# A change to a kernel

A Trainium2 kernel in Tile for eight cores. Each change is traced through the code before it is run; then its result is given, and at the end why.

## The inputs

From the reference program:

~~~python
D_MODEL = 1024
BATCH = 1
SEQ = 1024
DEPTH = 1
N_HEADS = 8
QK_NOPE_DIM = 64
QK_ROPE_DIM = 32
QK_DIM = QK_NOPE_DIM + QK_ROPE_DIM
V_DIM = 64
Q_LORA = 256
KV_LORA = 256
ROPE_THETA = 10000.0
Q_BLOCK = 128
F_GROUPS = 4
F_GROUP_DIM = 128
F_DIM = F_GROUPS * F_GROUP_DIM
N_BRANCH = 2
IN_DIM = Q_LORA + KV_LORA + QK_ROPE_DIM + F_DIM + N_BRANCH * D_MODEL
SPLITS = (Q_LORA, Q_LORA + KV_LORA, Q_LORA + KV_LORA + QK_ROPE_DIM, Q_LORA + KV_LORA + QK_ROPE_DIM + F_DIM)
PEER_HEADS = 8
PEER_NKEYS = 128
PEER_EXPERTS = PEER_NKEYS * PEER_NKEYS
PEER_QDIM = 256
PEER_HALF = PEER_QDIM // 2
PEER_TOPK = 16
PEER_CHUNK = 128
DN_ALPHA = (2.0 * DEPTH) ** 0.25
DN_BETA = (8.0 * DEPTH) ** -0.25
LN_EPS = 1e-5
RMS_EPS = 1e-6
kernel_name = "hybrid_mla_fnet_peer_deepnorm_encoder"
_drawn_inputs = setup_float32
def setup_float32(seed: int = 0) -> dict:
    key = jax.random.key(0)
    ks = jax.random.split(key, 24)
    f32 = jnp.float32
    def nrm(k, shape, scale):
        return jax.random.normal(k, shape, f32) * scale
    L = DEPTH
    return {
        'x': nrm(ks[0], (BATCH, SEQ, D_MODEL), 1.0),
        'ln0_g': 1.0 + nrm(ks[1], (D_MODEL,), 0.02),
        'ln0_b': nrm(ks[2], (D_MODEL,), 0.02),
        'w_in': nrm(ks[3], (L, D_MODEL, IN_DIM), D_MODEL ** -0.5),
        'b_in': nrm(ks[4], (L, IN_DIM), 0.02),
        'q_norm_g': 1.0 + nrm(ks[5], (L, Q_LORA), 0.02),
        'kv_norm_g': 1.0 + nrm(ks[6], (L, KV_LORA), 0.02),
        'w_uq': nrm(ks[7], (L, Q_LORA, N_HEADS * QK_DIM), Q_LORA ** -0.5),
        'w_uk': nrm(ks[8], (L, KV_LORA, N_HEADS * QK_NOPE_DIM), KV_LORA ** -0.5),
        'w_uv': nrm(ks[9], (L, KV_LORA, N_HEADS * V_DIM), DN_BETA * KV_LORA ** -0.5),
        'w_o_attn': nrm(ks[10], (L, N_HEADS * V_DIM, D_MODEL), (N_HEADS * V_DIM) ** -0.5),
        'w_fourier': nrm(ks[11], (L, F_DIM, D_MODEL), DN_BETA * F_DIM ** -0.5),
        'w_out': nrm(ks[12], (L, D_MODEL, D_MODEL), DN_BETA * D_MODEL ** -0.5),
        'b_out': nrm(ks[13], (L, D_MODEL), 0.02),
        'ln1_g': 1.0 + nrm(ks[14], (L, D_MODEL), 0.02),
        'ln1_b': nrm(ks[15], (L, D_MODEL), 0.02),
        'peer_w_q': nrm(ks[16], (L, D_MODEL, PEER_HEADS * PEER_QDIM), D_MODEL ** -0.5),
        'peer_keys': nrm(ks[17], (L, PEER_HEADS, 2, PEER_NKEYS, PEER_HALF), PEER_HALF ** -0.5),
        'peer_w_u': nrm(ks[18], (L, PEER_EXPERTS, D_MODEL), D_MODEL ** -0.5),
        'peer_w_v': nrm(ks[19], (L, PEER_EXPERTS, D_MODEL), DN_BETA),
        'ln2_g': 1.0 + nrm(ks[20], (L, D_MODEL), 0.02),
        'ln2_b': nrm(ks[21], (L, D_MODEL), 0.02),
    }
def setup_float32(seed=0):
    import zlib
    import numpy as np
    out = dict(_drawn_inputs(seed))
    spreads = {}
    factors = {'b_in': 3.416, 'q_norm_g': 8.0, 'kv_norm_g': 8.0, 'ln2_g': 2.958, 'ln2_b': 2.748}
    for name, (base, spread) in spreads.items():
        noise = np.random.default_rng([zlib.crc32(name.encode()), seed]).standard_normal(out[name].shape)
        drawn = base * np.exp(spread * noise) if base else spread * noise
        out[name] = __import__('jax').numpy.asarray(drawn.astype(out[name].dtype))
    for name, factor in factors.items():
        out[name] = (out[name] * factor).astype(out[name].dtype)
    return out
def setup_inputs():
    return {k: jnp.asarray(v).astype(jnp.bfloat16) for k, v in setup_float32(0).items()}
~~~

## The kernel

This version passes the check below. Parts that the changes do not touch are left out, as marked.

~~~python
import math
import ml_dtypes
import numpy as np
import concourse.bass as bass
import concourse.tile as tile
from concourse import mybir
from concourse.kernels.custom_comms.mesh import (
    tile_mesh_allgather_device,
    tile_mesh_alltoall_device,
    tile_mesh_reducescatter_device,
)
BF = mybir.dt.bfloat16
F32 = mybir.dt.float32
HF = mybir.dt.float16
I32 = mybir.dt.int32
ALU = mybir.AluOpType
ACT = mybir.ActivationFunctionType
AX = mybir.AxisListType
GROUPS = [list(range(8))]
WORLD = ("core_a", "core_b", "hbm")
ALPHA = 2.0 ** 0.25
LN_EPS = 1e-5
RMS_EPS = 1e-6
PAIRS = [(i, j) for i in range(16) for j in range(16) if (i + 1) * (j + 1) <= 16]
NC_ = len(PAIRS)
def input_shard_spec():
    return {
        "x": (None, WORLD, None),
        "peer_w_q": (None, None, WORLD),
        "peer_keys": (None, WORLD, None, None, None),
        "peer_w_u": (None, WORLD, None),
        "peer_w_v": (None, WORLD, None),
    }
# ... lines 34 to 52 left out
    identb = np.eye(128).astype(ml_dtypes.bfloat16)
    pos = np.arange(1024, dtype=np.float32)
# ... lines 55 to 61 left out
def kernel(tc, ins, outs):
# ... lines 63 to 65 left out
    t_dft = nc.inline_tensor(dft_s, name="tab_dft")
# ... lines 67 to 70 left out
    pid = nc.sync.partition_id()
    V, S, G, T = nc.vector, nc.scalar, nc.gpsimd, nc.tensor
    def rowb(name):
        ap = ins[name]
        ap = ap[0, :] if len(ap.shape) == 2 else ap[:]
        return ap.partition_broadcast(128)
    def after(dma, first):
        tc.add_manual_dep(dma.ins, first.ins.name,
                          mybir.DependencyInfo(mybir.DependencyClass.Sync, mybir.DependencyReason.DATA), reason="issue order")
# ... lines 80 to 82 left out
    ):
        def one(name):
            return psp.tile([128, 512], F32, name=name, tag="one", bufs=8)
        def oneh(name, dt=HF):
            return psp.tile([128, 1024], dt, name=name, tag="one", bufs=8)
        early_cm = tc.sbuf_pool(name="early", bufs=1)
        early = early_cm.__enter__()
        x_sb = early.tile([128, 1024], BF, name="x_sb", tag="x_sb")
        nc.sync.dma_start(x_sb[:], ins["x"][0, :, :])
        rows = early.tile([1, 2, 1024], BF, name="rows")
        rows2 = early.tile([1, 3, 1024], BF, name="rows2")
        b_in = early.tile([1, 3104], BF, name="b_in")
        qrow = early.tile([1, 512], BF, name="qrow")
        def row(dst, name):
            ap = ins[name]
            nc.scalar.dma_start(dst, ap[:, :] if len(ap.shape) == 2 else ap[:].unsqueeze(0))
        row(rows[:, 0, :], "ln0_g")
        row(rows[:, 1, :], "ln0_b")
        w_in = ins["w_in"][0].rearrange("(k p) c -> p k c", p=128)
        csm = per.tile([128, 7, 128], HF, name="csm")
        nc.sync.dma_start(csm[:], t_small[:, :].rearrange("p (a b) -> p a b", a=7))
        ident = csm[:, 0, :]
        wa = early.tile([128, 8, 1056], BF, name="wa", tag="RA", bufs=1)
        nc.sync.dma_start(wa[:, :, 256:544], w_in[:, :, 256:544])
        row(b_in[:], "b_in")
        row(qrow[:, 256:512], "kv_norm_g")
        row(qrow[:, 0:256], "q_norm_g")
        rp = early.tile([128, 64], F32, name="rp")
        nc.sync.dma_start(rp[:], t_rope[bass.ds(pid * 128, 128), :])
        w_uk = early.tile([128, 2, 512], BF, name="w_uk")
        nc.sync.dma_start(w_uk[:], ins["w_uk"][0].rearrange("(k p) c -> p k c", p=128))
        nc.sync.dma_start(wa[:, :, 0:256], w_in[:, :, 0:256])
        w_uv = early.tile([128, 2, 512], BF, name="w_uv")
        nc.sync.dma_start(w_uv[:], ins["w_uv"][0].rearrange("(k p) c -> p k c", p=128))
        w_uq = early.tile([128, 2, 768], BF, name="w_uq")
        nc.sync.dma_start(w_uq[:], ins["w_uq"][0].rearrange("(k p) c -> p k c", p=128))
        nc.sync.dma_start(wa[:, :, 544:1056], w_in[:, :, 544:1056])
        identb = per.tile([128, 128], BF, name="identb")
# ... lines 121 to 124 left out
        zt = early.tile([128, 512], HF, name="zt")
        G.memset(zt[:], 0.0)
        ones_row = per.tile([1, 128], BF, name="ones_row")
        V.memset(ones_row[:], 1.0)
        twos_row = per.tile([1, 128], BF, name="twos_row")
        V.memset(twos_row[:], 2.0)
        neghalf = per.tile([128, 1], F32, name="neghalf")
        V.memset(neghalf[:], -0.5)
        epst = per.tile([128, 1], F32, name="epst")
        V.memset(epst[:], LN_EPS)
        krp = early.tile([128, 128], HF, name="krp")
        G.memset(krp[:], 0.0)
        G.memset(krp[:, 96:97], 1.0)
        send_v = early.tile([128, 8, 65], HF, name="send_v")
        G.memset(send_v[:, :, 64:65], 1.0)
        def rstd_of(pool, var_ap, eps, name, mul=None):
            t1 = pool.tile([128, 1], F32, name=name + "_v", bufs=1)
            if mul is None:
                V.tensor_scalar(t1[:], var_ap, eps, None, ALU.add)
            else:
                V.tensor_scalar(t1[:], var_ap, mul, eps, ALU.mult, ALU.add)
            t2 = pool.tile([128, 1], F32, name=name + "_r", bufs=1)
            G.tensor_tensor(t2[:], t1[:], neghalf[:], ALU.pow)
            return t2
        def norm_stats(pool, src, name, p=slice(0, 128)):
            st = pool.tile([128, 2, 6], F32, name=name + "_st", bufs=1)
            V.bn_stats(st[p, 0, :], src[p, 0:512])
            V.bn_stats(st[p, 1, :], src[p, 512:1024])
            mv = pool.tile([128, 2], F32, name=name + "_mv", bufs=1)
            V.bn_aggr(mv[p], st[p].rearrange("p a b -> p (a b)"))
            return mv
        warm = one("warm")
        def warm_up(n):
            for _ in range(n):
                T.matmul(warm[:], zt[:, 0:128], zt[:], start=True, stop=True)
        warm_up(6)
        gb0 = [[one(f"gb0{i}{n}") for n in range(2)] for i in range(2)]
        for i in range(2):
            for n in range(2):
                T.matmul(gb0[i][n][:], ones_row[:], rows[:, i, n * 512:(n + 1) * 512], start=True, stop=True)
        warm_up(6)
        mv0 = norm_stats(early, x_sb, "ln0")
        rs0 = rstd_of(early, mv0[:, 1:2], LN_EPS, "ln0")
        t0 = early.tile([128, 1024], F32, name="t0", tag="f4", bufs=2)
        h_b = early.tile([128, 1024], HF, name="h_b", tag="h_b")
        hT = early.tile([128, 8, 128], HF, name="hT", tag="hT")
        for n in range(2):
            sl = slice(n * 512, (n + 1) * 512)
            V.scalar_tensor_tensor(t0[:, sl], x_sb[:, sl], mv0[:, 0:1], gb0[0][n][:], ALU.subtract, ALU.mult)
        for n in range(2):
            sl = slice(n * 512, (n + 1) * 512)
            V.scalar_tensor_tensor(h_b[:, sl], t0[:, sl], rs0[:], gb0[1][n][:], ALU.mult, ALU.add)
# ... lines 177 to 179 left out
            S.copy(hT[:, 4 * n:4 * n + 4].rearrange("p a b -> p (a b)"), pt[:, 0:512])
        p_qg = one("p_qg")
        T.matmul(p_qg[:], ones_row[:], qrow[:], start=True, stop=True)
        qg = early.tile([128, 512], BF, name="qg")
        S.copy(qg[:], p_qg[:])
        def proj(ps, w, c0, n, b0_):
            T.matmul(ps, ones_row[:], b_in[:, b0_:b0_ + n], start=True, stop=False)
            for k in range(8):
                T.matmul(ps, hT[:, k, :], w[:, k, c0:c0 + n], start=False, stop=(k == 7))
        send_k = early.tile([128, 8, 128], HF, name="send_k")
        KT = early.tile([128, 8, 1024], HF, name="KT")
        p_kv = one("p_kv")
        proj(p_kv[:, 0:288], wa, 256, 288, 256)
        p_cq = one("p_cq")
        proj(p_cq[:, 0:256], wa, 0, 256, 0)
        ss = early.tile([128, 2], F32, name="ss")
        sq = early.tile([128, 256], F32, name="sq", bufs=2)
        S.activation(sq[:], p_kv[:, 0:256], ACT.Square, accum_out=ss[:, 1:2])
        rkv = rstd_of(early, ss[:, 1:2], RMS_EPS, "rkv", mul=1.0 / 256)
        kr = early.tile([128, 32], F32, name="kr")
        V.tensor_copy(kr[:], p_kv[:, 256:288])
        ka = early.tile([128, 32], F32, name="ka")
        kb = early.tile([128, 32], F32, name="kb")
        V.tensor_tensor(ka[:], kr[:], rp[:, 0:32], ALU.mult)
        V.tensor_tensor(kb[:, 0:16], kr[:, 16:32], rp[:, 32:48], ALU.mult)
        V.tensor_tensor(kb[:, 16:32], kr[:, 0:16], rp[:, 48:64], ALU.mult)
        V.tensor_tensor(krp[:, 64:96], ka[:], kb[:], ALU.add)
        cn = early.tile([128, 512], HF, name="cn")
# ... lines 208 to 211 left out
        pt = oneh("cT_ps")
        T.transpose(pt[:, 0:128], cn[:, 256:384], ident)
        T.transpose(pt[:, 128:256], cn[:, 384:512], ident)
        cT = early.tile([128, 2, 128], HF, name="cT")
        V.tensor_copy(cT[:].rearrange("p a b -> p (a b)"), pt[:, 0:256])
        for i in range(2):
# ... lines 218 to 222 left out
            (V.tensor_copy if i else S.copy)(send_k[0:64, 4 * i:4 * i + 4, :].rearrange("p a b -> p (a b)"), pk[0:64, :])
        tile_mesh_allgather_device(tc, KT[:], send_k[:].rearrange("p a b -> p (a b)"), "R p f -> S p R f", replica_groups=GROUPS)
        pv = one("pv")
        for k in range(2):
            T.matmul(pv[:], cT[:, k, :], w_uv[:, k, :], start=(k == 0), stop=(k == 1))
        V.tensor_copy(send_v[:, :, 0:64], pv[:].rearrange("p (h v) -> p h v", h=8))
        p_z = one("p_z")
        proj(p_z[:], wa, 544, 512, 544)
        zs = early.tile([128, 512], HF, name="zs")
        S.copy(zs[:], p_z[:])
        VZ = early.tile([128, 8448], HF, name="VZ", tag="RA", bufs=1)
        Vt = VZ[:, 0:4160].rearrange("p (r f) -> p r f", r=8)
# ... lines 235 to 237 left out
        sq2 = early.tile([128, 256], F32, name="sq", bufs=2)
        S.activation(sq2[:], p_cq[:, 0:256], ACT.Square, accum_out=ss[:, 0:1])
        rq = rstd_of(early, ss[:, 0:1], RMS_EPS, "rq", mul=1.0 / 256)
        V.scalar_tensor_tensor(cn[:, 0:256], p_cq[:, 0:256], rq[:], qg[:, 0:256], ALU.mult, ALU.mult)
        ptc = oneh("ptc")
        T.transpose(ptc[:, 0:128], cn[:, 0:128], ident)
        T.transpose(ptc[:, 128:256], cn[:, 128:256], ident)
        cqT = early.tile([128, 2, 128], HF, name="cqT")
        V.tensor_copy(cqT[:].rearrange("p a b -> p (a b)"), ptc[:, 0:256])
        qs = early.tile([128, 8, 96], F32, name="qs", tag="f4", bufs=2)
        qsf = qs[:].rearrange("p a b -> p (a b)")
        for n0, n in ((0, 512), (512, 256)):
            p_q = one("p_q")
            for k in range(2):
                T.matmul(p_q[:, 0:n], cqT[:, k, :], w_uq[:, k, n0:n0 + n], start=(k == 0), stop=(k == 1))
            S.activation(qsf[:, n0:n0 + n], p_q[:, 0:n], ACT.Copy, scale=96.0 ** -0.5)
        qa = early.tile([128, 8, 97], HF, name="qa")
        V.tensor_copy(qa[:, :, 0:64], qs[:, :, 0:64])
        q1 = early.tile([128, 8, 32], F32, name="q1")
        q2 = early.tile([128, 8, 32], F32, name="q2")
# ... lines 258 to 261 left out
        QT = early.tile([97, 8, 128], HF, name="QT")
# ... lines 263 to 266 left out
        QT2 = early.tile([97, 8, 128], HF, name="QT2", tag="x_sb")
        oT_in = early.tile([128, 8, 64], HF, name="oT_in")
        mx = early.tile([128, 8, 2], F32, name="mx")
        dft = early.tile([128, 8, 256], HF, name="dft", tag="dft")
        wg = per.tile([128, 8, 2048], BF, name="wg", tag="W1")
        gt = early.tile([128, 2048], HF, name="gt")
        ha = early.tile([128, 1024], F32, name="ha")
        S.activation(ha[:], h_b[:], ACT.Copy, scale=ALPHA)
        def pass_a(h):
            first = None
            for n in range(2):
                pa = one("pa")
                mm = T.matmul(pa[:], QT[0:96, h, :], KT[0:96, 4 * n:4 * n + 4, h * 128:(h + 1) * 128], start=True, stop=True)
                first = first or mm
                V.tensor_reduce(mx[:, h, n:n + 1], pa[:], axis=AX.X, op=ALU.max, negate=True)
            V.tensor_tensor(qa[:, h, 96:97], mx[:, h, 0:1], mx[:, h, 1:2], ALU.min)
            ptq2 = oneh("ptq2")
            T.transpose(ptq2[0:97, 0:128], qa[:, h, :], ident)
            V.tensor_copy(QT2[:, h, :], ptq2[0:97, 0:128])
            return first
        def pass_b(h, po):
            PT = early.tile([128, 1024], HF, name="PT", tag="PT", bufs=2)
            for n in range(2):
                pb = one("pb")
                for r in range(4):
                    T.matmul(pb[:, r * 128:(r + 1) * 128], KT[0:97, 4 * n + r, h * 128:(h + 1) * 128], QT2[:, h, :], start=True, stop=True)
                S.activation(PT[:, n * 512:(n + 1) * 512], pb[:], ACT.Exp)
            for r in range(8):
                T.matmul(po[:, (h % 4) * 65:(h % 4) * 65 + 65], PT[:, r * 128:(r + 1) * 128], Vt[:, r, h * 65:(h + 1) * 65], start=(r == 0), stop=(r == 7))
        def gate(n):
            pg = one("pg")
            proj(pg[:], wg, n * 512, 512, 1056 + n * 512)
            S.activation(gt[:, n * 512:(n + 1) * 512], pg[:], ACT.Tanh, scale=0.5)
        firsts = [pass_a(h) for h in range(3)]
        def load(dst, src, h):
            after(nc.sync.dma_start(dst, src), firsts[h])
        load(dft[:], t_dft[bass.ds(pid * 128, 128), :].rearrange("p (a b) -> p a b", a=8), 0)
        for i, n in enumerate((2, 3, 0, 1)):
            load(wg[:, :, n * 512:(n + 1) * 512], w_in[:, :, 1056 + n * 512:1568 + n * 512], 2 if i else 0)
        wo = per.tile([128, 16, 1024], BF, name="wo", tag="W2")
        load(wo[:, 4:8, :], ins["w_fourier"][0].rearrange("(k p) c -> p k c", p=128), 2)
        load(wo[:, 0:4, :], ins["w_o_attn"][0].rearrange("(k p) c -> p k c", p=128), 2)
        load(wo[:, 8:16, :], ins["w_out"][0].rearrange("(k p) c -> p k c", p=128), 2)
        keys = early.tile([128, 2, 128], BF, name="keys")
        load(keys[:], ins["peer_keys"][0, 0].rearrange("c n k -> n c k"), 2)
        wq = per.tile([128, 8, 256], BF, name="wq")
        load(wq[:], ins["peer_w_q"][0].rearrange("(k p) c -> p k c", p=128), 2)
        pos = [one("po0"), None]
        rc = early.tile([128, 2, 4], F32, name="rc")
        oT = early.tile([128, 4, 128], HF, name="oT")
        def finish_o(i):
            po4 = pos[i][:, 0:260].rearrange("p (h v) -> p h v", h=4)
            V.reciprocal(rc[:, i, :].unsqueeze(2), po4[:, :, 64:65])
            V.tensor_tensor(oT_in[:, 4 * i:4 * i + 4, :], po4[:, :, 0:64], rc[:, i, :].unsqueeze(2).broadcast_to([128, 4, 64]), ALU.mult)
            pto = oneh("pto")
            of = oT_in[:, 4 * i:4 * i + 4, :].rearrange("p h v -> p (h v)")
            for k in range(2):
                T.transpose(pto[:, k * 128:(k + 1) * 128], of[:, k * 128:(k + 1) * 128], ident)
            V.tensor_copy(oT[:, 2 * i:2 * i + 2].rearrange("p a b -> p (a b)"), pto[:, 0:256])
        for h in range(8):
            pass_b(h, pos[h // 4])
            if h + 3 < 8:
                pass_a(h + 3)
            if h == 3:
                finish_o(0)
                pos[1] = one("po1")
            if h >= 4 and h % 2 == 1:
                gate(2 if h == 5 else 3)
        finish_o(1)
        UV = early.tile([128, 4, 2, 128], HF, name="UV", tag="mb")
# ... lines 337 to 341 left out
        yT = early.tile([128, 4, 128], HF, name="yT")
        py = one("py")
# ... lines 344 to 347 left out
        gate(0)
        gate(1)
        wu = ins["peer_w_u"][0].rearrange("(a b) d -> b a d", b=128)
        wraw = per.tile([128, 16, 1024], BF, name="wraw", tag="W1")
        for a in (0, 4):
            nc.sync.dma_start(wraw[:, a:a + 4, :], wu[:, a:a + 4, :])
        keysT = per.tile([128, 2, 128], BF, name="keysT")
        ptk = oneh("ptk", BF)
        for k in range(2):
            T.transpose(ptk[:, k * 128:(k + 1) * 128], keys[:, k, :], identb[:])
        S.copy(keysT[:].rearrange("p a b -> p (a b)"), ptk[:, 0:256])
        g1 = early.tile([128, 1024], BF, name="g1")
        b1 = early.tile([128, 1024], BF, name="b1")
        for i, dst in ((0, g1), (1, b1)):
# ... lines 362 to 365 left out
        m1 = early.tile([128, 1024], F32, name="m1", tag="f4", bufs=2)
        m2 = early.tile([128, 1024], F32, name="m2", tag="f4", bufs=2)
        mb = early.tile([128, 1024], HF, name="mb", tag="mb")
        mT = early.tile([128, 8, 128], HF, name="mT", tag="hT")
        for n in range(2):
# ... lines 371 to 375 left out
        pr = [one("pr0"), one("pr1")]
        for n in range(2):
            T.matmul(pr[n][:], twos_row[:], rows2[:, 2, n * 512:(n + 1) * 512], start=True, stop=False)
        for n in range(2):
# ... lines 380 to 385 left out
            ptm = oneh("ptm")
# ... lines 387 to 389 left out
        for n in range(2):
            for k in range(8):
                T.matmul(pr[n][:], mT[:, k, :], wo[:, 8 + k, n * 512:(n + 1) * 512], start=False, stop=(k == 7))
        r1 = early.tile([128, 1024], F32, name="r1", tag="f4", bufs=2)
        st1 = early.tile([128, 2, 6], F32, name="st1")
        for n in range(2):
            sl = slice(n * 512, (n + 1) * 512)
            V.scalar_tensor_tensor(r1[:, sl], pr[n][:], 0.5, ha[:, sl], ALU.mult, ALU.add)
            V.bn_stats(st1[:, n, :], r1[:, sl])
        mv1 = early.tile([128, 2], F32, name="mv1")
        V.bn_aggr(mv1[:], st1[:].rearrange("p a b -> p (a b)"))
        rs1 = rstd_of(early, mv1[:, 1:2], LN_EPS, "ln1")
        t1 = early.tile([128, 1024], F32, name="t1", tag="f4", bufs=2)
        h1_b = per.tile([128, 1024], HF, name="h1_b")
        h1T = per.tile([128, 8, 128], HF, name="h1T")
# ... lines 405 to 407 left out
        for n in range(2):
# ... lines 409 to 413 left out
            S.copy(h1T[:, 4 * n:4 * n + 4].rearrange("p a b -> p (a b)"), pt[:, 0:512])
        XT = per.tile([128, 8, 8, 128], HF, name="XT", tag="XT")
        tile_mesh_allgather_device(tc, XT[:].rearrange("p r k t -> p r (k t)"), h1T[:].rearrange("p k t -> p (k t)"),
                                   "R p f -> S p R f", replica_groups=GROUPS)
        wuT = per.tile([128, 16, 8, 128], BF, name="wuT", tag="W2")
        def turn_wu(a):
            ptw = oneh("ptw", BF)
            for k in range(8):
                T.transpose(ptw[:, k * 128:(k + 1) * 128], wraw[:, a, k * 128:(k + 1) * 128], identb[:])
            (V.tensor_copy if a < 8 and a % 3 else S.copy)(wuT[:, a].rearrange("p k b -> p (k b)"), ptw[:])
        for a in range(8):
            turn_wu(a)
# ... lines 426 to 428 left out
        cint = late.tile([128, 128 + NC_], I32, name="cint")
        nc.sync.dma_start(cint[:], t_ints[:, :])
        qT = late.tile([128, 2, 1024], HF, name="qT", tag="gr0")
        first = None
# ... lines 433 to 441 left out
        sp = late.tile([128, 16, 128], F32, name="sp", tag="sp")
# ... lines 443 to 449 left out
        hg = late.tile([128, 16, 8, 8, 16], BF, name="hg", tag="hg")
        def expert_a(a, n):
            ph = one("ph")
            for k in range(8):
                T.matmul(ph[:], wuT[:, a, k, :], XT[:, :, k, 64 * n:64 * n + 64], start=(k == 0), stop=(k == 7))
            S.activation(hg[:, a, 4 * n:4 * n + 4].rearrange("p q r t -> p r q t"), ph[:].rearrange("p (r q t) -> p r q t", r=8, q=4), ACT.Gelu)
        def products(i0, i1):
            for i in range(i0, i1):
                if i % 2 == 0 and 2 <= i <= 16:
                    turn_wu(i // 2 + 7)
                expert_a(i // 2, i % 2)
        sv = late.tile([128, 8, 2, 16], F32, name="sv")
        for hc in range(16):
            h, c = divmod(hc, 2)
            V.max(sv[:, h, c, 0:8], sp[:, hc, :])
            sp2 = late.tile([128, 128], F32, name="sp2", bufs=2)
            V.match_replace(sp2[:], sv[:, h, c, 0:8], sp[:, hc, :], -3.0e38)
            V.max(sv[:, h, c, 8:16], sp2[:])
        si_i = late.tile([128, 256], I32, name="si_i")
        V.tensor_scalar(si_i[:], sv[:].rearrange("p a b c -> p (a b c)").bitcast(I32), 127, None, ALU.bitwise_and)
        si2 = late.tile([128, 2, 8, 16, 2], HF, name="si2")
        for j in range(2):
            V.tensor_copy(si2[:, :, :, :, j], si_i[:].rearrange("p (h c i) -> p c h i", h=8, c=2))
        cand = late.tile([128, 8, NC_], F32, name="cand")
# ... lines 474 to 482 left out
        cv = late.tile([128, 8, 16], F32, name="cv")
        for h in range(8):
            V.max(cv[:, h, 0:8], cand[:, h, :])
            cd2 = late.tile([128, NC_], F32, name="cd2", bufs=2)
            V.match_replace(cd2[:], cv[:, h, 0:8], cand[:, h, :], -3.0e38)
            V.max(cv[:, h, 8:16], cd2[:])
        dv = late.tile([128, 8, 16], F32, name="dv")
        V.tensor_tensor(dv[:], cv[:], cv[:, :, 0:1].broadcast_to([128, 8, 16]), ALU.subtract)
        products(0, 7)
        ex = late.tile([128, 8, 16], F32, name="ex")
        S.activation(ex[:], dv[:], ACT.Exp)
        ij = late.tile([128, 2, 8, 16], I32, name="ij")
# ... lines 495 to 497 left out
        ijf = late.tile([128, 2, 8, 16], HF, name="ijf")
        V.tensor_copy(ijf[:], ij[:])
        route = late.tile([128, 8, 3, 16], HF, name="route")
        io16 = csm[:, 3:5, :].rearrange("p a b -> p (a b)").rearrange("p (i k) -> p i k", i=16).unsqueeze(1).broadcast_to([128, 8, 16, 16])
        for c in range(2):
            eq = late.tile([128, 8, 16, 16], HF, name="eq", tag="gr1")
# ... lines 504 to 509 left out
        sm = late.tile([128, 8], F32, name="sm")
        V.reduce_sum(sm[:], ex[:], axis=AX.X)
        rsm = late.tile([128, 8], F32, name="rsm")
        V.reciprocal(rsm[:], sm[:])
        V.tensor_tensor(route[:, :, 2, :], ex[:], rsm[:].unsqueeze(2).broadcast_to([128, 8, 16]), ALU.mult)
        rin = late.tile([128, 8, 3, 16], HF, name="rin")
        tile_mesh_alltoall_device(tc, rin[:].rearrange("p r c k -> p r (c k)"), route[:].rearrange("p r c k -> p r (c k)"), replica_groups=GROUPS)
        products(7, 15)
        rch = late.tile([128, 3, 8, 16], HF, name="rch")
        V.tensor_copy(rch[:], rin[:].rearrange("p r c k -> p c r k"))
        rT = late.tile([128, 3, 128], HF, name="rT")
# ... lines 521 to 528 left out
        LR = {}
        def hot(c, t0):
            return rT[:, c, t0:t0 + 8].rearrange("p (t j) -> p t j", j=2).unsqueeze(2).broadcast_to([128, 4, 128, 2])
        def onehots(v):
            L = late.tile([128, 4, 128, 2], HF, name="L", tag="L", bufs=2)
            R = late.tile([128, 4, 128, 2], HF, name="R", tag="R", bufs=2)
            V.tensor_tensor(L[:], iota2, hot(1, v * 8), ALU.is_equal)
            V.tensor_tensor(R[:], iota2, hot(0, v * 8), ALU.is_equal)
            V.tensor_tensor(R[:], R[:], hot(2, v * 8), ALU.mult)
            LR[v] = (L, R)
        def gate_group(u):
            q, uu = divmod(u, 4)
            if uu == 0:
                gsl.append(late.tile([128, 8, 16, 16], BF, name="gs", tag="gs", bufs=2))
            if u % 2 == 0:
                onehots(u // 2)
            L, R = LR[u // 2]
# ... lines 546 to 551 left out
            if uu == 3:
                if q % 4 == 0:
                    grt.append(late.tile([128, 4, 8, 16, 16], BF, name=f"gr{q // 4}", tag=f"gr{q // 4}"))
# ... lines 555 to 566 left out
        wv = per.tile([128, 16, 1024], BF, name="wv", tag="W1")
# ... lines 568 to 570 left out
        ysum = [late.tile([128, 1024], BF, name=f"ysum{i}") for i in range(3)]
# ... lines 572 to 574 left out
        o_b = late.tile([128, 1024], BF, name="o_b")
        gb2 = late.tile([128, 2, 1024], BF, name="gb2", tag="sp")
        nc.sync.dma_start(gb2[:, 0], rowb("ln2_g"))
        nc.sync.dma_start(gb2[:, 1], rowb("ln2_b"))
        r2 = late.tile([128, 1024], F32, name="r2", tag="gs", bufs=2)
        t2 = late.tile([128, 1024], F32, name="t2", tag="gs", bufs=2)
        def finish(i):
# ... lines 582 to 584 left out
            sd = late.tile([128, 1], F32, name=f"sd{i}")
            S.activation(sd[p], mv2[p, 1:2], ACT.Sqrt, bias=epst[p])
            rs2 = late.tile([128, 1], F32, name=f"rs2{i}")
# ... lines 588 to 590 left out
            oall = (late.tile([128, 8, 1024], BF, name=f"oall{i}", tag=f"gr{i - 1}") if i else per.tile([128, 8, 1024], BF, name="oall0", tag="XT"))
            tile_mesh_allgather_device(tc, oall[p], o_b[p], "R p f -> S p R f", replica_groups=GROUPS)
            nc.sync.dma_start(out[0].rearrange("(r p) f -> p r f", p=128)[p], oall[p])
        for q in range(4):
            for p in (2 * q, 2 * q + 1):
# ... lines 596 to 602 left out
                ysrc = late.tile([128, 1024], BF, name="ysrc", tag="ysrc", bufs=2)
# ... lines 604 to 610 left out
~~~

## The check

Each version is built for the chip and then run in the instruction-level simulator with its race detector on. The run must end, and the outputs must be finite and agree with the reference within bounds. A version can fail by a data race, a semaphore race, a deadlock, NaN or inf, wrong values, a read of memory that it has not written, or a refusal by the build. The simulator fills memory that was never written with NaN and refuses most reads of bytes that still belong to an earlier tile. Tile gives a tile its slot at its first write; tiles of one tag take their slots in the order in which the code first writes them, while other ready work may be reordered; a deadlock over slots is found when the kernel is built.

## Change 1, to the kernel above

~~~diff
--- before.py
+++ after.py
@@ -89,41 +89,44 @@
         early = early_cm.__enter__()
         x_sb = early.tile([128, 1024], BF, name="x_sb", tag="x_sb")
         nc.sync.dma_start(x_sb[:], ins["x"][0, :, :])
-        rows = early.tile([1, 2, 1024], BF, name="rows")
+        g0 = early.tile([128, 1024], BF, name="g0", tag="g01")
+        b0 = early.tile([128, 1024], BF, name="b0", tag="b01")
+        nc.sync.dma_start(g0[:], rowb("ln0_g"))
+        nc.sync.dma_start(b0[:], rowb("ln0_b"))
         rows2 = early.tile([1, 3, 1024], BF, name="rows2")
         b_in = early.tile([1, 3104], BF, name="b_in")
         qrow = early.tile([1, 512], BF, name="qrow")
         def row(dst, name):
             ap = ins[name]
             nc.scalar.dma_start(dst, ap[:, :] if len(ap.shape) == 2 else ap[:].unsqueeze(0))
-        row(rows[:, 0, :], "ln0_g")
-        row(rows[:, 1, :], "ln0_b")
+        row(b_in[:], "b_in")
+        row(qrow[:, 256:512], "kv_norm_g")
+        row(qrow[:, 0:256], "q_norm_g")
         w_in = ins["w_in"][0].rearrange("(k p) c -> p k c", p=128)
         csm = per.tile([128, 7, 128], HF, name="csm")
         nc.sync.dma_start(csm[:], t_small[:, :].rearrange("p (a b) -> p a b", a=7))
         ident = csm[:, 0, :]
         wa = early.tile([128, 8, 1056], BF, name="wa", tag="RA", bufs=1)
         nc.sync.dma_start(wa[:, :, 256:544], w_in[:, :, 256:544])
-        row(b_in[:], "b_in")
-        row(qrow[:, 256:512], "kv_norm_g")
-        row(qrow[:, 0:256], "q_norm_g")
         rp = early.tile([128, 64], F32, name="rp")
         nc.sync.dma_start(rp[:], t_rope[bass.ds(pid * 128, 128), :])
+        nc.sync.dma_start(wa[:, :, 0:256], w_in[:, :, 0:256])
         w_uk = early.tile([128, 2, 512], BF, name="w_uk")
         nc.sync.dma_start(w_uk[:], ins["w_uk"][0].rearrange("(k p) c -> p k c", p=128))
-        nc.sync.dma_start(wa[:, :, 0:256], w_in[:, :, 0:256])
         w_uv = early.tile([128, 2, 512], BF, name="w_uv")
         nc.sync.dma_start(w_uv[:], ins["w_uv"][0].rearrange("(k p) c -> p k c", p=128))
         w_uq = early.tile([128, 2, 768], BF, name="w_uq")
         nc.sync.dma_start(w_uq[:], ins["w_uq"][0].rearrange("(k p) c -> p k c", p=128))
         nc.sync.dma_start(wa[:, :, 544:1056], w_in[:, :, 544:1056])
+        wg = per.tile([128, 8, 2048], BF, name="wg", tag="W1")
+        nc.sync.dma_start(wg[:, :, 1024:1536], w_in[:, :, 2080:2592])
         identb = per.tile([128, 128], BF, name="identb")
         nc.scalar.dma_start(identb[:], t_identb[:, :])
         row(rows2[:, 0, :], "ln1_g")
         row(rows2[:, 1, :], "ln1_b")
         row(rows2[:, 2, :], "b_out")
         zt = early.tile([128, 512], HF, name="zt")
-        G.memset(zt[:], 0.0)
+        V.memset(zt[:], 0.0)
         ones_row = per.tile([1, 128], BF, name="ones_row")
         V.memset(ones_row[:], 1.0)
         twos_row = per.tile([1, 128], BF, name="twos_row")
@@ -153,16 +156,13 @@
             mv = pool.tile([128, 2], F32, name=name + "_mv", bufs=1)
             V.bn_aggr(mv[p], st[p].rearrange("p a b -> p (a b)"))
             return mv
-        warm = one("warm")
         def warm_up(n):
+            w = one("warm")
             for _ in range(n):
-                T.matmul(warm[:], zt[:, 0:128], zt[:], start=True, stop=True)
-        warm_up(6)
-        gb0 = [[one(f"gb0{i}{n}") for n in range(2)] for i in range(2)]
-        for i in range(2):
-            for n in range(2):
-                T.matmul(gb0[i][n][:], ones_row[:], rows[:, i, n * 512:(n + 1) * 512], start=True, stop=True)
-        warm_up(6)
+                T.matmul(w[:], zt[:, 0:128], zt[:], start=True, stop=True)
+        order_cm = tc.manual_schedule(engines={mybir.EngineType.PE, mybir.EngineType.DVE, mybir.EngineType.Activation})
+        order_cm.__enter__()
+        warm_up(13)
         mv0 = norm_stats(early, x_sb, "ln0")
         rs0 = rstd_of(early, mv0[:, 1:2], LN_EPS, "ln0")
         t0 = early.tile([128, 1024], F32, name="t0", tag="f4", bufs=2)
@@ -170,14 +170,16 @@
         hT = early.tile([128, 8, 128], HF, name="hT", tag="hT")
         for n in range(2):
             sl = slice(n * 512, (n + 1) * 512)
-            V.scalar_tensor_tensor(t0[:, sl], x_sb[:, sl], mv0[:, 0:1], gb0[0][n][:], ALU.subtract, ALU.mult)
+            V.scalar_tensor_tensor(t0[:, sl], x_sb[:, sl], mv0[:, 0:1], g0[:, sl], ALU.subtract, ALU.mult)
         for n in range(2):
             sl = slice(n * 512, (n + 1) * 512)
-            V.scalar_tensor_tensor(h_b[:, sl], t0[:, sl], rs0[:], gb0[1][n][:], ALU.mult, ALU.add)
+            V.scalar_tensor_tensor(h_b[:, sl], t0[:, sl], rs0[:], b0[:, sl], ALU.mult, ALU.add)
             pt = oneh("hT_ps")
             for k in range(4):
                 T.transpose(pt[:, k * 128:(k + 1) * 128], h_b[:, n * 512 + k * 128:n * 512 + (k + 1) * 128], ident)
-            S.copy(hT[:, 4 * n:4 * n + 4].rearrange("p a b -> p (a b)"), pt[:, 0:512])
+            (V.tensor_copy if n else S.copy)(hT[:, 4 * n:4 * n + 4].rearrange("p a b -> p (a b)"), pt[:, 0:512])
+            if n == 0:
+                warm_up(1)
         p_qg = one("p_qg")
         T.matmul(p_qg[:], ones_row[:], qrow[:], start=True, stop=True)
         qg = early.tile([128, 512], BF, name="qg")
@@ -190,42 +192,64 @@
         KT = early.tile([128, 8, 1024], HF, name="KT")
         p_kv = one("p_kv")
         proj(p_kv[:, 0:288], wa, 256, 288, 256)
-        p_cq = one("p_cq")
-        proj(p_cq[:, 0:256], wa, 0, 256, 0)
         ss = early.tile([128, 2], F32, name="ss")
         sq = early.tile([128, 256], F32, name="sq", bufs=2)
         S.activation(sq[:], p_kv[:, 0:256], ACT.Square, accum_out=ss[:, 1:2])
-        rkv = rstd_of(early, ss[:, 1:2], RMS_EPS, "rkv", mul=1.0 / 256)
         kr = early.tile([128, 32], F32, name="kr")
         V.tensor_copy(kr[:], p_kv[:, 256:288])
         ka = early.tile([128, 32], F32, name="ka")
         kb = early.tile([128, 32], F32, name="kb")
         V.tensor_tensor(ka[:], kr[:], rp[:, 0:32], ALU.mult)
         V.tensor_tensor(kb[:, 0:16], kr[:, 16:32], rp[:, 32:48], ALU.mult)
+        rkv = rstd_of(early, ss[:, 1:2], RMS_EPS, "rkv", mul=1.0 / 256)
         V.tensor_tensor(kb[:, 16:32], kr[:, 0:16], rp[:, 48:64], ALU.mult)
         V.tensor_tensor(krp[:, 64:96], ka[:], kb[:], ALU.add)
+        p_cq = one("p_cq")
+        proj(p_cq[:, 0:256], wa, 0, 256, 0)
         cn = early.tile([128, 512], HF, name="cn")
         V.scalar_tensor_tensor(cn[:, 256:512], p_kv[:, 0:256], rkv[:], qg[:, 256:512], ALU.mult, ALU.mult)
         ptk_ = oneh("krT_ps")
         T.transpose(ptk_[:, 0:128], krp[:], ident)
         S.copy(send_k[64:128], ptk_[64:128, 0:128].unsqueeze(1).broadcast_to([64, 8, 128]))
+        sq2 = early.tile([128, 256], F32, name="sq", bufs=2)
+        S.activation(sq2[:], p_cq[:, 0:256], ACT.Square, accum_out=ss[:, 0:1])
+        warm_up(1)
         pt = oneh("cT_ps")
         T.transpose(pt[:, 0:128], cn[:, 256:384], ident)
         T.transpose(pt[:, 128:256], cn[:, 384:512], ident)
         cT = early.tile([128, 2, 128], HF, name="cT")
         V.tensor_copy(cT[:].rearrange("p a b -> p (a b)"), pt[:, 0:256])
+        warm_up(2)
+        rq = rstd_of(early, ss[:, 0:1], RMS_EPS, "rq", mul=1.0 / 256)
         for i in range(2):
             pk = one("pk")
             for j in range(4):
                 h = 4 * i + j
                 for k in range(2):
                     T.matmul(pk[0:64, j * 128:(j + 1) * 128], w_uk[:, k, h * 64:(h + 1) * 64], cT[:, k, :], start=(k == 0), stop=(k == 1))
-            (V.tensor_copy if i else S.copy)(send_k[0:64, 4 * i:4 * i + 4, :].rearrange("p a b -> p (a b)"), pk[0:64, :])
+            if i:
+                V.tensor_copy(send_k[0:64, 4:8, :].rearrange("p a b -> p (a b)"), pk[0:64, :])
+            else:
+                S.copy(send_k[0:64, 0:4, :].rearrange("p a b -> p (a b)"), pk[0:64, :])
         tile_mesh_allgather_device(tc, KT[:], send_k[:].rearrange("p a b -> p (a b)"), "R p f -> S p R f", replica_groups=GROUPS)
         pv = one("pv")
         for k in range(2):
             T.matmul(pv[:], cT[:, k, :], w_uv[:, k, :], start=(k == 0), stop=(k == 1))
-        V.tensor_copy(send_v[:, :, 0:64], pv[:].rearrange("p (h v) -> p h v", h=8))
+        V.scalar_tensor_tensor(cn[:, 0:256], p_cq[:, 0:256], rq[:], qg[:, 0:256], ALU.mult, ALU.mult)
+        S.copy(send_v[:, :, 0:64], pv[:].rearrange("p (h v) -> p h v", h=8))
+        ptc = oneh("ptc")
+        T.transpose(ptc[:, 0:128], cn[:, 0:128], ident)
+        T.transpose(ptc[:, 128:256], cn[:, 128:256], ident)
+        cqT = early.tile([128, 2, 128], HF, name="cqT")
+        V.tensor_copy(cqT[:].rearrange("p a b -> p (a b)"), ptc[:, 0:256])
+        warm_up(2)
+        qs = early.tile([128, 8, 96], F32, name="qs", tag="f4", bufs=2)
+        qsf = qs[:].rearrange("p a b -> p (a b)")
+        for n0, n in ((0, 512), (512, 256)):
+            p_q = one("p_q")
+            for k in range(2):
+                T.matmul(p_q[:, 0:n], cqT[:, k, :], w_uq[:, k, n0:n0 + n], start=(k == 0), stop=(k == 1))
+            S.activation(qsf[:, n0:n0 + n], p_q[:, 0:n], ACT.Copy, scale=96.0 ** -0.5)
         p_z = one("p_z")
         proj(p_z[:], wa, 544, 512, 544)
         zs = early.tile([128, 512], HF, name="zs")
@@ -235,22 +259,6 @@
         evz = VZ[:, 4160:8256].rearrange("p (r f) -> p r f", r=8)
         tile_mesh_allgather_device(tc, Vt, send_v[:].rearrange("p a b -> p (a b)"), "R p f -> S p R f", replica_groups=GROUPS)
         tile_mesh_allgather_device(tc, evz, zs[:], "R p f -> S p R f", replica_groups=GROUPS)
-        sq2 = early.tile([128, 256], F32, name="sq", bufs=2)
-        S.activation(sq2[:], p_cq[:, 0:256], ACT.Square, accum_out=ss[:, 0:1])
-        rq = rstd_of(early, ss[:, 0:1], RMS_EPS, "rq", mul=1.0 / 256)
-        V.scalar_tensor_tensor(cn[:, 0:256], p_cq[:, 0:256], rq[:], qg[:, 0:256], ALU.mult, ALU.mult)
-        ptc = oneh("ptc")
-        T.transpose(ptc[:, 0:128], cn[:, 0:128], ident)
-        T.transpose(ptc[:, 128:256], cn[:, 128:256], ident)
-        cqT = early.tile([128, 2, 128], HF, name="cqT")
-        V.tensor_copy(cqT[:].rearrange("p a b -> p (a b)"), ptc[:, 0:256])
-        qs = early.tile([128, 8, 96], F32, name="qs", tag="f4", bufs=2)
-        qsf = qs[:].rearrange("p a b -> p (a b)")
-        for n0, n in ((0, 512), (512, 256)):
-            p_q = one("p_q")
-            for k in range(2):
-                T.matmul(p_q[:, 0:n], cqT[:, k, :], w_uq[:, k, n0:n0 + n], start=(k == 0), stop=(k == 1))
-            S.activation(qsf[:, n0:n0 + n], p_q[:, 0:n], ACT.Copy, scale=96.0 ** -0.5)
         qa = early.tile([128, 8, 97], HF, name="qa")
         V.tensor_copy(qa[:, :, 0:64], qs[:, :, 0:64])
         q1 = early.tile([128, 8, 32], F32, name="q1")
@@ -268,10 +276,7 @@
         oT_in = early.tile([128, 8, 64], HF, name="oT_in")
         mx = early.tile([128, 8, 2], F32, name="mx")
         dft = early.tile([128, 8, 256], HF, name="dft", tag="dft")
-        wg = per.tile([128, 8, 2048], BF, name="wg", tag="W1")
         gt = early.tile([128, 2048], HF, name="gt")
-        ha = early.tile([128, 1024], F32, name="ha")
-        S.activation(ha[:], h_b[:], ACT.Copy, scale=ALPHA)
         def pass_a(h):
             first = None
             for n in range(2):
@@ -280,37 +285,33 @@
                 first = first or mm
                 V.tensor_reduce(mx[:, h, n:n + 1], pa[:], axis=AX.X, op=ALU.max, negate=True)
             V.tensor_tensor(qa[:, h, 96:97], mx[:, h, 0:1], mx[:, h, 1:2], ALU.min)
+            return first
+        def turn_q(h):
             ptq2 = oneh("ptq2")
             T.transpose(ptq2[0:97, 0:128], qa[:, h, :], ident)
-            V.tensor_copy(QT2[:, h, :], ptq2[0:97, 0:128])
-            return first
-        def pass_b(h, po):
-            PT = early.tile([128, 1024], HF, name="PT", tag="PT", bufs=2)
+            S.copy(QT2[:, h, :], ptq2[0:97, 0:128])
+        PTs = {}
+        def pass_b(h):
+            PT = early.tile([128, 1024], HF, name="PT", tag="PT", bufs=3)
+            PTs[h] = PT
             for n in range(2):
                 pb = one("pb")
                 for r in range(4):
                     T.matmul(pb[:, r * 128:(r + 1) * 128], KT[0:97, 4 * n + r, h * 128:(h + 1) * 128], QT2[:, h, :], start=True, stop=True)
                 S.activation(PT[:, n * 512:(n + 1) * 512], pb[:], ACT.Exp)
+        def values(h):
             for r in range(8):
-                T.matmul(po[:, (h % 4) * 65:(h % 4) * 65 + 65], PT[:, r * 128:(r + 1) * 128], Vt[:, r, h * 65:(h + 1) * 65], start=(r == 0), stop=(r == 7))
+                T.matmul(pos[h // 4][:, (h % 4) * 65:(h % 4) * 65 + 65], PTs[h][:, r * 128:(r + 1) * 128], Vt[:, r, h * 65:(h + 1) * 65], start=(r == 0), stop=(r == 7))
         def gate(n):
             pg = one("pg")
             proj(pg[:], wg, n * 512, 512, 1056 + n * 512)
             S.activation(gt[:, n * 512:(n + 1) * 512], pg[:], ACT.Tanh, scale=0.5)
-        firsts = [pass_a(h) for h in range(3)]
-        def load(dst, src, h):
-            after(nc.sync.dma_start(dst, src), firsts[h])
-        load(dft[:], t_dft[bass.ds(pid * 128, 128), :].rearrange("p (a b) -> p a b", a=8), 0)
-        for i, n in enumerate((2, 3, 0, 1)):
-            load(wg[:, :, n * 512:(n + 1) * 512], w_in[:, :, 1056 + n * 512:1568 + n * 512], 2 if i else 0)
-        wo = per.tile([128, 16, 1024], BF, name="wo", tag="W2")
-        load(wo[:, 4:8, :], ins["w_fourier"][0].rearrange("(k p) c -> p k c", p=128), 2)
-        load(wo[:, 0:4, :], ins["w_o_attn"][0].rearrange("(k p) c -> p k c", p=128), 2)
-        load(wo[:, 8:16, :], ins["w_out"][0].rearrange("(k p) c -> p k c", p=128), 2)
-        keys = early.tile([128, 2, 128], BF, name="keys")
-        load(keys[:], ins["peer_keys"][0, 0].rearrange("c n k -> n c k"), 2)
-        wq = per.tile([128, 8, 256], BF, name="wq")
-        load(wq[:], ins["peer_w_q"][0].rearrange("(k p) c -> p k c", p=128), 2)
+        gate(2)
+        warm_up(3)
+        firsts = [pass_a(0), pass_a(1)]
+        turn_q(0)
+        firsts.append(pass_a(2))
+        turn_q(1)
         pos = [one("po0"), None]
         rc = early.tile([128, 2, 4], F32, name="rc")
         oT = early.tile([128, 4, 128], HF, name="oT")
@@ -318,46 +319,67 @@
             po4 = pos[i][:, 0:260].rearrange("p (h v) -> p h v", h=4)
             V.reciprocal(rc[:, i, :].unsqueeze(2), po4[:, :, 64:65])
             V.tensor_tensor(oT_in[:, 4 * i:4 * i + 4, :], po4[:, :, 0:64], rc[:, i, :].unsqueeze(2).broadcast_to([128, 4, 64]), ALU.mult)
+        def turn_o(i):
             pto = oneh("pto")
             of = oT_in[:, 4 * i:4 * i + 4, :].rearrange("p h v -> p (h v)")
             for k in range(2):
                 T.transpose(pto[:, k * 128:(k + 1) * 128], of[:, k * 128:(k + 1) * 128], ident)
             V.tensor_copy(oT[:, 2 * i:2 * i + 2].rearrange("p a b -> p (a b)"), pto[:, 0:256])
         for h in range(8):
-            pass_b(h, pos[h // 4])
+            pass_b(h)
             if h + 3 < 8:
-                pass_a(h + 3)
-            if h == 3:
+                firsts.append(pass_a(h + 3))
+            if h:
+                values(h - 1)
+            if h == 4:
                 finish_o(0)
                 pos[1] = one("po1")
-            if h >= 4 and h % 2 == 1:
-                gate(2 if h == 5 else 3)
+            if h + 2 < 8:
+                turn_q(h + 2)
+            if h == 5:
+                turn_o(0)
+            if h < 7:
+                warm_up(1)
+        gate(3)
+        values(7)
         finish_o(1)
+        def load(dst, src, h):
+            after(nc.sync.dma_start(dst, src), firsts[h])
+        load(dft[:], t_dft[bass.ds(pid * 128, 128), :].rearrange("p (a b) -> p a b", a=8), 0)
+        for n in (3, 0, 1):
+            load(wg[:, :, n * 512:(n + 1) * 512], w_in[:, :, 1056 + n * 512:1568 + n * 512], 3)
+        wo = per.tile([128, 16, 1024], BF, name="wo", tag="W2")
+        load(wo[:, 4:8, :], ins["w_fourier"][0].rearrange("(k p) c -> p k c", p=128), 3)
+        load(wo[:, 0:4, :], ins["w_o_attn"][0].rearrange("(k p) c -> p k c", p=128), 3)
+        load(wo[:, 8:16, :], ins["w_out"][0].rearrange("(k p) c -> p k c", p=128), 3)
+        keys = early.tile([128, 2, 128], BF, name="keys")
+        load(keys[:], ins["peer_keys"][0, 0].rearrange("c n k -> n c k"), 3)
+        wq = per.tile([128, 8, 256], BF, name="wq")
+        load(wq[:], ins["peer_w_q"][0].rearrange("(k p) c -> p k c", p=128), 3)
         UV = early.tile([128, 4, 2, 128], HF, name="UV", tag="mb")
         for g in range(4):
             pu = one("pu")
             for s in range(8):
                 T.matmul(pu[:, 0:256], evz[:, s, g * 128:(g + 1) * 128], dft[:, s, :], start=(s == 0), stop=(s == 7))
             V.tensor_copy(UV[:, g].rearrange("p a b -> p (a b)"), pu[:, 0:256])
+            if g == 0:
+                turn_o(1)
+        gate(0)
         yT = early.tile([128, 4, 128], HF, name="yT")
         py = one("py")
         for g in range(4):
             T.matmul(py[:, g * 128:(g + 1) * 128], csm[:, 1, :], UV[:, g, 0, :], start=True, stop=False)
             T.matmul(py[:, g * 128:(g + 1) * 128], csm[:, 2, :], UV[:, g, 1, :], start=False, stop=True)
         V.tensor_copy(yT[:].rearrange("p a b -> p (a b)"), py[:])
-        gate(0)
         gate(1)
         wu = ins["peer_w_u"][0].rearrange("(a b) d -> b a d", b=128)
         wraw = per.tile([128, 16, 1024], BF, name="wraw", tag="W1")
         for a in (0, 4):
             nc.sync.dma_start(wraw[:, a:a + 4, :], wu[:, a:a + 4, :])
-        keysT = per.tile([128, 2, 128], BF, name="keysT")
-        ptk = oneh("ptk", BF)
-        for k in range(2):
-            T.transpose(ptk[:, k * 128:(k + 1) * 128], keys[:, k, :], identb[:])
-        S.copy(keysT[:].rearrange("p a b -> p (a b)"), ptk[:, 0:256])
-        g1 = early.tile([128, 1024], BF, name="g1")
-        b1 = early.tile([128, 1024], BF, name="b1")
+        ha = early.tile([128, 1024], F32, name="ha")
+        S.activation(ha[:], h_b[:], ACT.Copy, scale=ALPHA)
+        g1 = early.tile([128, 1024], BF, name="g1", tag="g01")
+        b1 = early.tile([128, 1024], BF, name="b1", tag="b01")
         for i, dst in ((0, g1), (1, b1)):
             for n in range(2):
                 pgb = one("pgb")
@@ -367,15 +389,14 @@
         m2 = early.tile([128, 1024], F32, name="m2", tag="f4", bufs=2)
         mb = early.tile([128, 1024], HF, name="mb", tag="mb")
         mT = early.tile([128, 8, 128], HF, name="mT", tag="hT")
+        warm_up(4)
         for n in range(2):
             sl = slice(n * 512, (n + 1) * 512)
             pyf = one("pyf")
             for k in range(4):
                 T.matmul(pyf[:], yT[:, k, :], wo[:, 4 + k, sl], start=(k == 0), stop=(k == 3))
             V.scalar_tensor_tensor(m2[:, sl], gt[:, 1024 + n * 512:1536 + n * 512], 1.0, pyf[:], ALU.add, ALU.mult)
-        pr = [one("pr0"), one("pr1")]
-        for n in range(2):
-            T.matmul(pr[n][:], twos_row[:], rows2[:, 2, n * 512:(n + 1) * 512], start=True, stop=False)
+        warm_up(4)
         for n in range(2):
             sl = slice(n * 512, (n + 1) * 512)
             pya = one("pya")
@@ -383,19 +404,37 @@
                 T.matmul(pya[:], oT[:, k, :], wo[:, k, sl], start=(k == 0), stop=(k == 3))
             V.scalar_tensor_tensor(m1[:, sl], gt[:, sl], 1.0, pya[:], ALU.add, ALU.mult)
             V.tensor_tensor(mb[:, sl], m1[:, sl], m2[:, sl], ALU.add)
+        keysT = per.tile([128, 2, 128], BF, name="keysT")
+        warm_up(2)
+        for n in range(2):
             ptm = oneh("ptm")
             for k in range(4):
                 T.transpose(ptm[:, k * 128:(k + 1) * 128], mb[:, n * 512 + k * 128:n * 512 + (k + 1) * 128], ident)
             S.copy(mT[:, 4 * n:4 * n + 4].rearrange("p a b -> p (a b)"), ptm[:, 0:512])
-        for n in range(2):
+            warm_up(2)
+        pr = [one("pr0"), one("pr1")]
+        for n in range(2):
+            T.matmul(pr[n][:], twos_row[:], rows2[:, 2, n * 512:(n + 1) * 512], start=True, stop=False)
+        r1 = early.tile([128, 1024], F32, name="r1", tag="f4", bufs=2)
+        st1 = early.tile([128, 2, 6], F32, name="st1")
+        for n in range(2):
+            sl = slice(n * 512, (n + 1) * 512)
             for k in range(8):
                 T.matmul(pr[n][:], mT[:, k, :], wo[:, 8 + k, n * 512:(n + 1) * 512], start=False, stop=(k == 7))
-        r1 = early.tile([128, 1024], F32, name="r1", tag="f4", bufs=2)
-        st1 = early.tile([128, 2, 6], F32, name="st1")
-        for n in range(2):
-            sl = slice(n * 512, (n + 1) * 512)
             V.scalar_tensor_tensor(r1[:, sl], pr[n][:], 0.5, ha[:, sl], ALU.mult, ALU.add)
             V.bn_stats(st1[:, n, :], r1[:, sl])
+        ptk = oneh("ptk", BF)
+        for k in range(2):
+            T.transpose(ptk[:, k * 128:(k + 1) * 128], keys[:, k, :], identb[:])
+        S.copy(keysT[:].rearrange("p a b -> p (a b)"), ptk[:, 0:256])
+        wuT = per.tile([128, 16, 8, 128], BF, name="wuT", tag="W2")
+        def turn_wu(a, copy):
+            ptw = oneh("ptw", BF)
+            for k in range(8):
+                T.transpose(ptw[:, k * 128:(k + 1) * 128], wraw[:, a, k * 128:(k + 1) * 128], identb[:])
+            copy(wuT[:, a].rearrange("p k b -> p (k b)"), ptw[:])
+        for a in range(3):
+            turn_wu(a, S.copy)
         mv1 = early.tile([128, 2], F32, name="mv1")
         V.bn_aggr(mv1[:], st1[:].rearrange("p a b -> p (a b)"))
         rs1 = rstd_of(early, mv1[:, 1:2], LN_EPS, "ln1")
@@ -405,24 +444,20 @@
         for n in range(2):
             sl = slice(n * 512, (n + 1) * 512)
             V.scalar_tensor_tensor(t1[:, sl], r1[:, sl], mv1[:, 0:1], g1[:, sl], ALU.subtract, ALU.mult)
+        warm_up(4)
         for n in range(2):
             sl = slice(n * 512, (n + 1) * 512)
             V.scalar_tensor_tensor(h1_b[:, sl], t1[:, sl], rs1[:], b1[:, sl], ALU.mult, ALU.add)
             pt = oneh("h1T_ps")
             for k in range(4):
                 T.transpose(pt[:, k * 128:(k + 1) * 128], h1_b[:, n * 512 + k * 128:n * 512 + (k + 1) * 128], ident)
-            S.copy(h1T[:, 4 * n:4 * n + 4].rearrange("p a b -> p (a b)"), pt[:, 0:512])
+            (V.tensor_copy if n else S.copy)(h1T[:, 4 * n:4 * n + 4].rearrange("p a b -> p (a b)"), pt[:, 0:512])
         XT = per.tile([128, 8, 8, 128], HF, name="XT", tag="XT")
         tile_mesh_allgather_device(tc, XT[:].rearrange("p r k t -> p r (k t)"), h1T[:].rearrange("p k t -> p (k t)"),
                                    "R p f -> S p R f", replica_groups=GROUPS)
-        wuT = per.tile([128, 16, 8, 128], BF, name="wuT", tag="W2")
-        def turn_wu(a):
-            ptw = oneh("ptw", BF)
-            for k in range(8):
-                T.transpose(ptw[:, k * 128:(k + 1) * 128], wraw[:, a, k * 128:(k + 1) * 128], identb[:])
-            (V.tensor_copy if a < 8 and a % 3 else S.copy)(wuT[:, a].rearrange("p k b -> p (k b)"), ptw[:])
-        for a in range(8):
-            turn_wu(a)
+        for a in range(3, 8):
+            turn_wu(a, S.copy if a % 2 else V.tensor_copy)
+        order_cm.__exit__(None, None, None)
         early_cm.__exit__(None, None, None)
         late_cm = tc.sbuf_pool(name="late", bufs=1, reuse_waits="tile")
         late = late_cm.__enter__()
@@ -456,7 +491,7 @@
         def products(i0, i1):
             for i in range(i0, i1):
                 if i % 2 == 0 and 2 <= i <= 16:
-                    turn_wu(i // 2 + 7)
+                    turn_wu(i // 2 + 7, S.copy)
                 expert_a(i // 2, i % 2)
         sv = late.tile([128, 8, 2, 16], F32, name="sv")
         for hc in range(16):
~~~

### Trace

Step 1. The hunks, in order.
- `rows` gives way to `g0`/`b0` [128,1024] BF, tags `g01`/`b01`, filled by `rowb` broadcasts. The `b_in` and `qrow` loads move up, and `wa` columns 0:256 load before `w_uk`.
- `wg` (tag `W1`) is created early with one DMA into columns 1024:1536. `zt` is cleared on V.
- `warm_up` takes a fresh `one` tile per call. `tc.manual_schedule` opens for PE, DVE and Activation.
- LN0 reads `g0`/`b0` from SBUF. The second `hT` copy moves to V.
- `p_cq`, `sq2`, `rq`, `ptc`, `cqT` and `qs` move up. `send_v` is filled by S.
- `ha` moves later. `pass_a` loses its transpose to `turn_q`, `pass_b` loses its value matmuls to `values`, and `PT` gets bufs=3.
- `gate(2)` moves before the heads and `gate(3)` to just after the head loop. `load` and all its DMAs but that of `wg` columns 1024:1536 move behind `finish_o(1)`.
- `finish_o` is split with `turn_o`. `gate(0)` moves before `yT`.
- `g1`/`b1` share tags with `g0`/`b0`. `pr`, `r1`, `keysT` and `wuT` are reordered, and `turn_wu` takes its copy function. The manual schedule closes before `early` exits.

Step 2. LN0 operands. `nc.sync.dma_start(g0[:], rowb("ln0_g"))` fills all 128 partitions, and `b0` likewise. The reads are `g0[:, sl]` and `b0[:, sl]`, width 512, all in SBUF starting at partition 0, so both tensor inputs start in one quadrant. Both tiles are written ahead of their reads in code order.

Step 3. Can `g1`, sharing `g01` with one buffer, overwrite `g0` too soon? The last `g0` read is the `t0` product, and the last `b0` read is the `h_b` product. `g1` is written only after the gates, and `hT` comes from `h_b`. The slot's release depends on those reads, which lie far earlier on V, so nothing circular arises.

Step 4. `p_cq` and PSUM slots. Tiles first written from `p_cq` on: p_cq, krT_ps, warm, cT_ps, warm, pk, pk, pv. That is eight, and `ptc` is the ninth. `p_cq` is last read by the `cn[:, 0:256]` product on V, which waits for `rq` (from `sq2` on S) and `qg`, none of which needs a later PE instruction. `ptc` transposes `cn[:, 0:128]`, so it must follow that product anyway. Even if every other slot were held, `p_cq` would be free by then.

Step 5. The K side. `krp[:, 96:97]` is set to 1.0 and `krp[:, 64:96]` written before the `krT_ps` transpose. `send_k[64:128]` is copied from it, and `send_k[0:64]` comes in two halves, 0:4 on S and 4:8 on V. All 128 partitions are written before the gather. `send_v[:, :, 0:64]` is written by S and column 64 by the G memset, both before the `Vt` gather.

Step 6. The head pipeline. Before the loop: `pass_a(0)`, `pass_a(1)`, `turn_q(0)`, `pass_a(2)`, `turn_q(1)`.
- h=0: `pass_b(0)` writes PT0, then `pass_a(3)` and `turn_q(2)`.
- h=1: `pass_b(1)` reads `QT2[:, 1, :]`, written by `turn_q(1)`; then `pass_a(4)`, `values(0)`, `turn_q(3)`.
- h=3: `pass_b(3)` needs a fourth `PT` in three slots. PT0 was last read by `values(0)` at h=1, earlier on PE.
- h=4: `values(3)`, then `finish_o(0)`, and only then `pos[1] = one("po1")`.
- h=5: `values(4)` uses `pos[1]`.
- h=7: `pass_b(7)` reads the `QT2` slice of `turn_q(7)` from h=5; `values(6)`. `values(7)` follows the loop.
Each `qa[:, h, 96:97]` is written by `pass_a(h)` before `turn_q(h)`. Under fixed order no instruction here waits on one behind it.

Step 7. Value accumulation groups. Each head in `po` starts with `start=(r == 0)` and ends its eight matmuls before the next head in that bank starts. The PSUM page of the Trainium skill says the first matmul's flag clears written bits over the bank, not data. Finished columns of earlier heads keep their sums, and the groups are not interleaved.

Step 8. `gate(2)`. It calls `proj(pg[:], wg, 1024, 512, 2080)`. The weights read are `wg[:, k, 1024:1536]`. The early DMA writes exactly `wg[:, :, 1024:1536]` from `w_in[:, :, 2080:2592]`, and 1056 + 2·512 = 2080. This gate has its data.

Step 9. `gate(3)`: who writes `wg[:, k, 1536:2048]` before it reads? The call sits after the loop:
`gate(3)` / `values(7)` / `finish_o(1)` / `def load(dst, src, h):` / `load(dft...)` / `for n in (3, 0, 1): load(wg[:, :, n * 512:(n + 1) * 512], ...)`.
So `proj(pg[:], wg, 1536, 512, 2592)` is recorded on PE before any instruction writes those columns. The only earlier write to `wg` covers 1024:1536. In the old code all four loads preceded the loop, and `gate(3)` ran at h=7 behind them.

Step 10. Could dependency tracking still put the load first? Dependencies follow the order in which accesses are recorded. A read recorded before a write makes the write wait for the read. The DMA for n=3 is therefore held behind the eight `gate(3)` matmuls; its manual edge from `firsts[3]` only adds another earlier predecessor. PE is also in manual order. The read precedes the write on every schedule.

Step 11. What lies in those bytes? `wg` is the first tile shown under tag `W1`; `wraw` and `wv` come later. Columns 1536:2048 of every k, 8·512 BF elements a partition, have no writer, so no printed line supplies them. The simulator's fill there is NaN. The bias matmul with `start=True` is sound, but the first k=0 matmul already takes unwritten bytes as its moving operand.

Step 12. Consequence if the run went on: `pg` gets NaN, `S.activation(gt[:, 1536:2048], ..., ACT.Tanh)` carries it, and `m2[:, 512:1024]` takes `gt` at 1536:2048. NaN then reaches `mb`, `mT` and h1. This is a symptom of the earlier read.

Step 13. Other loads after the move. `dft` is loaded before `pu`. `wg` parts 0 and 1 are loaded before `gate(0)` and `gate(1)`. `wo` is loaded before `pyf`, `pya` and `pr`, and `keys` before `ptk`. Only part 3 is consumed too soon.

Step 14. Tags `W1`, `W2` and `f4`. `wraw` is written after `gate(1)`, the last `wg` read. `wuT` is first written after the `pr` matmuls, the last `wo` reads. `f4` goes t0, qs, m2, m1, r1, t1; r1 takes a slot after `mb` is formed, before `t1`. None of these needs a later instruction to free it.

Step 15. Ranking. The unwritten read of `wg[:, :, 1536:2048]` by `gate(3)` is certain on every schedule and precedes any visible NaN in an output. No build refusal, cycle or race emerged from the printed lines. The expected failure is the read of never-written memory; a report as NaN is the nearest alternative.

Verdict before the run: it reads memory that it has not written, or goes out of bounds (chance of passing: 3 in 100).

### Result

The version read memory that it had not written, or went out of bounds.

~~~text
concourse.bass_interp.WorkerFailure: Worker process crashed during simulation: 1 (exit code 1), 2 (exit code 1), 3 (exit code 1), 4 (exit code 1), 5 (exit code 1), 6 (exit code 1), 7 (exit code 1), 8 (exit code 1)
Worker 1 raised RuntimeError: Attempt to read data for sbuf tensor wg_131 (id: 18) accessed memory that's uninitialized
(The other workers' errors are in this exception's `raised`, and on stderr.)
~~~

## Trying a fix

Step 9 found this: the `wg_131` of the message is the `wg` tile, whose columns 1536:2048 `gate(3)` reads before the n=3 load is recorded. The loads must precede the gate; placing all three tail calls behind them keeps the changed order on PE.

~~~diff
--- before.py
+++ after.py
@@ -341,7 +341,4 @@
             if h < 7:
                 warm_up(1)
-        gate(3)
-        values(7)
-        finish_o(1)
         def load(dst, src, h):
             after(nc.sync.dma_start(dst, src), firsts[h])
@@ -357,4 +354,7 @@
         wq = per.tile([128, 8, 256], BF, name="wq")
         load(wq[:], ins["peer_w_q"][0].rearrange("(k p) c -> p k c", p=128), 3)
+        gate(3)
+        values(7)
+        finish_o(1)
         UV = early.tile([128, 4, 2, 128], HF, name="UV", tag="mb")
         for g in range(4):
~~~

All four column parts of `wg` are then written before their gates, and `gate(3)` waits for the n=3 DMA. That DMA's one manual dependency is on `firsts[3]`, an earlier matmul, so no cycle arises from it. The order on PE, DVE and Activation stays as changed, and no tile or byte is added. The remaining risk is a later fault that the crash hid, in the manual order, a shared tag or a left-out line. Chance of passing: 85 in 100.

The patched version passed the check.

The run confirms that the moved calls remove the unwritten read, and that the manual order and shared tags pass in the simulator; the patched version was not run on a chip. This is a cure: `gate(3)` now depends on its load, while PE keeps `gate(3)`, then `values(7)`. Of the change, only the place of the loads behind these three calls is given up. "The loads must precede the gate" is too broad: for `gate(3)` only the n=3 load must.

## Why change 1 failed

Tile derives its dependencies from the accesses in traced order, so a read traced before a write gets no dependency on it; the write is instead held behind the read. In the kernel before the change, all four `load(wg...)` calls stood before the head loop, ahead of every gate. A chip would be harmed too, by the failing code's own order: the matmuls would take whatever SBUF held as gate weights (not run).

The trace in hindsight. Steps 8 to 11 decided it, and they hold. The recount agrees: 1056 + 3·512 = 2592, and 8·512 elements a partition stand unwritten. Step 1 has one slip, which the verdict does not use: it lists `p_cq` among what moves up, but `proj(p_cq[:, 0:256], wa, 0, 256, 0)` moves down, from just behind the `p_kv` projection to behind the write of `krp[:, 64:96]`. The first result settles what step 15 left open: the read is refused before any NaN reaches an output. The patched version's pass supports the closings of steps 4, 6 and 14 on slots and order in the simulator. Step 10 rests on Tile tracking accesses in traced order, which fits the message and the pass.

To carry over. When a block of loads moves past a loop, or a consumer is hoisted, match each column slice the consumer reads with a write traced before it; a manual edge on the load does not make an earlier-traced reader wait.
